# A change to a kernel

A Trainium2 kernel in Tile. Each change is traced through the code before it is run; then its result is given, and at the end why.

## The inputs

From the reference program:

~~~python
D_MODEL = 1024
BATCH = 1
SEQ = 512
DEPTH = 2
DEC_BATCH = 8
DEC_SEQ = 8
PAST_LEN = 256
PAGE_SIZE = 128
BRANCH_WIDTH = D_MODEL // 2
N_BRANCH = 3
S5_WIDTH = BRANCH_WIDTH
S5_GROUP = 16
S5_GROUPS = S5_WIDTH // S5_GROUP
S5_STATE = 64
FOX_HEAD_DIM = 64
FOX_HEADS = BRANCH_WIDTH // FOX_HEAD_DIM
FOX_WIDTH = FOX_HEADS * FOX_HEAD_DIM
Q_BLOCK = 128
SSD_WIDTH = BRANCH_WIDTH
SSD_HEAD_DIM = 64
SSD_HEADS = SSD_WIDTH // SSD_HEAD_DIM
SSD_GROUPS = 2
SSD_STATE = 128
SSD_CONV = 4
SSD_CHUNK = 128
SSD_CONV_DIM = SSD_WIDTH + 2 * SSD_GROUPS * SSD_STATE
D_IN = N_BRANCH * D_MODEL + S5_WIDTH + 3 * FOX_WIDTH + FOX_HEADS + SSD_WIDTH + SSD_CONV_DIM + SSD_HEADS
D_FF = ((8 * D_MODEL // 3 + 127) // 128) * 128
N_EXPERTS = 8
TOP_K = 2
D_FF_EXPERT = D_MODEL
N_DENSE = (DEPTH + 1) // 2
N_MOE = DEPTH // 2
ALPHA = (2 * DEPTH) ** 0.25
BETA = (8 * DEPTH) ** -0.25
LN_EPS = 1e-5
RMS_EPS = 1e-5
kernel_name = 'hybrid_s5_fox_ssd_decoder_step'
~~~

The reference program's inputs, by name, type and shape:

~~~text
x_prompt: float32 [1, 512, 1024]
x_sample: float32 [8, 8, 1024]
cache_k: float32 [2, 20, 128, 8, 64]
cache_v: float32 [2, 20, 128, 8, 64]
cache_logf: float32 [2, 20, 128, 8]
page_table: int32 [8, 2]
state_s5_re: float32 [2, 8, 32, 64]
state_s5_im: float32 [2, 8, 32, 64]
state_conv: float32 [2, 8, 3, 1024]
state_ssd: float32 [2, 8, 8, 64, 128]
w_in: float32 [2, 1024, 6672]
b_gate: float32 [2, 3, 1024]
b_fgate: float32 [2, 8]
s5_lam_re: float32 [2, 32, 64]
s5_lam_im: float32 [2, 32, 64]
s5_log_dt: float32 [2, 32]
s5_b_re: float32 [2, 32, 64, 16]
s5_b_im: float32 [2, 32, 64, 16]
s5_c_re: float32 [2, 32, 16, 64]
s5_c_im: float32 [2, 32, 16, 64]
s5_d: float32 [2, 512]
s5_w_glu: float32 [2, 512, 512]
s5_b_glu: float32 [2, 512]
ssd_conv_w: float32 [2, 4, 1024]
ssd_conv_b: float32 [2, 1024]
ssd_dt_bias: float32 [2, 8]
ssd_a_log: float32 [2, 8]
ssd_d: float32 [2, 8]
ssd_norm_w: float32 [2, 512]
w_branch_s5: float32 [2, 512, 1024]
w_branch_fox: float32 [2, 512, 1024]
w_branch_ssd: float32 [2, 512, 1024]
w_o: float32 [2, 1024, 1024]
ln1_g: float32 [2, 1024]
ln1_b: float32 [2, 1024]
ln2_g: float32 [2, 1024]
ln2_b: float32 [2, 1024]
ffn_w_gate: float32 [1, 1024, 2816]
ffn_w_up: float32 [1, 1024, 2816]
ffn_w_down: float32 [1, 2816, 1024]
moe_w_router: float32 [1, 1024, 8]
moe_b_router: float32 [1, 8]
moe_w_gate: float32 [1, 8, 1024, 1024]
moe_w_up: float32 [1, 8, 1024, 1024]
moe_w_down: float32 [1, 8, 1024, 1024]
~~~

## The kernel

This version passes the check below. Parts that the changes do not touch are left out, as marked.

~~~python
import math
from contextlib import ExitStack
import concourse.bass as bass
import concourse.tile as tile
from concourse import mybir
from concourse._compat import with_exitstack
F32 = mybir.dt.float32
F32R = mybir.dt.float32r
I32 = mybir.dt.int32
U32 = mybir.dt.uint32
AF = mybir.ActivationFunctionType
OP = mybir.AluOpType
AX = mybir.AxisListType
ET = mybir.EngineType
PSUM = bass.MemoryType.PSUM
DRAM = bass.MemoryType.DRAM
P = 128
D = 1024
NP_ = 512
NB, NS = 8, 8
T = NP_ + NB * NS
HF = T // 2
# ... lines 23 to 28 left out
NE, FE = 8, 1024
CAP = 192
FLAG, SLAG = 2, 1
@with_exitstack
def decoder_step(ctx, tc, A, O):
    nc = tc.nc
    act, dve, pool, pe, sp = nc.scalar, nc.vector, nc.gpsimd, nc.tensor, nc.sync
    consts = ctx.enter_context(tc.tile_pool(name="consts", bufs=1))
    wk = ctx.enter_context(tc.tile_pool(name="wk", bufs=2))
    ps = ctx.enter_context(tc.tile_pool(name="ps", bufs=1, space=PSUM))
    dr = ctx.enter_context(tc.tile_pool(name="dr", bufs=1, space=DRAM))
    xx = ctx.enter_context(ExitStack())
    xp_ = xx.enter_context(tc.tile_pool(name="xx", bufs=1))
    wp = xx.enter_context(tc.tile_pool(name="wp", bufs=2))
    ctx.enter_context(tc.manual_schedule(engines={ET.SP}))
    cur = {}
    def U(tag, shape, dt=F32, name="u"):
        return cur["pool"].tile(shape, dt, name=name, tag=tag, bufs=cur["bufs"][tag])
# ... lines 47 to 50 left out
    def phase(name, **bufs):
        st_ = ExitStack()
        cur["pool"] = st_.enter_context(tc.tile_pool(name=name, bufs=1, reuse_waits="tile"))
        cur["bufs"] = bufs
        return st_
    def W5(name="w"):
        return U("W", [P, 512], F32, name)
    def V5(name="v"):
        return wk.tile([P, 512], F32, name=name, tag="v5", bufs=4)
    def MM(n=HF, name="mm"):
        return ps.tile([P, 512], F32, name=name, tag="mm", bufs=2)
    def PX(name="px"):
        return ps.tile([P, 512], F32, name=name, tag="px", bufs=2)
    def PA(name="pa"):
        return ps.tile([P, 512], F32, name=name, tag="pa", bufs=1)
    def PF(name="pf"):
        return ps.tile([P, 512], F32, name=name, tag="pf", bufs=2)
    def P5(name="p5"):
        return ps.tile([P, 512], F32, name=name, tag="p5", bufs=1)
    def cp(out, in_):
        return act.activation(out, in_, AF.Copy)
    def mul(e, out, a, b):
        e.tensor_tensor(out, a, b, op=OP.mult)
    def add(e, out, a, b):
        e.tensor_tensor(out, a, b, op=OP.add)
    def sub(e, out, a, b):
        e.tensor_tensor(out, a, b, op=OP.subtract)
    def stt(out, a, s, b, op0, op1):
        dve.scalar_tensor_tensor(out, a, s, b, op0=op0, op1=op1)
    def split(hi, lo, src, scale=1.0):
# ... lines 81 to 87 left out
    def bc(ap, axis, n):
        u = ap.unsqueeze(axis)
        shp = list(u.shape)
        shp[axis] = n
        return u.to_broadcast(shp)
    def dexp(out, x, n):
        ki_ = wk.tile([P, 80], I32, name="eki", bufs=1)
        f = wk.tile([P, 3, 80], F32, name="ef", bufs=1)
# ... lines 96 to 107 left out
    pool.iota(jp, pattern=[[1, P]], base=0, channel_multiplier=-1)
# ... lines 109 to 115 left out
    ones = br[:, 0:P]
# ... lines 117 to 120 left out
    pool.iota(pidx, pattern=[[0, 1]], base=0, channel_multiplier=1)
# ... lines 122 to 126 left out
    pool.iota(lb, pattern=[[1, 8], [0, 8]], base=0, channel_multiplier=0)
# ... lines 128 to 140 left out
    pool.iota(e8, pattern=[[1, 8]], base=0, channel_multiplier=0)
# ... lines 142 to 144 left out
    tokid = consts.tile([P, 5], I32, name="tokid")
    pool.iota(tokid, pattern=[[P, 5]], base=0, channel_multiplier=1)
    dve.tensor_scalar(blkc, e8[:64], pb[:64], None, op0=OP.is_equal)
    qv = wk.tile([P, 512], I32, name="qv", tag="v5", bufs=4)[:64, 0:64]
    pool.iota(qv, pattern=[[8, 8], [1, 8]], base=0, channel_multiplier=-1)
# ... lines 150 to 154 left out
    eps = consts.tile([P, 2], F32, name="eps")
# ... lines 156 to 162 left out
    sp.dma_start(out=pgt, in_=pt_flat.unsqueeze(0).to_broadcast([P, 16]))
# ... lines 164 to 167 left out
        dve.tensor_tensor(t, t, pidx.to_broadcast([P, 16]), op=OP.add)
# ... lines 169 to 171 left out
    def tr(out, in_, n):
        pe.transpose(out, in_, ident[:n, :n])
    def load_x():
        xs = A["x_sample"].rearrange("b t d -> (b t) d")
        for i in range(5):
            n = P if i < 4 else 64
            src = A["x_prompt"][0, i * P:(i + 1) * P, :] if i < 4 else xs
            xt = U("A", [P, D], name="xt")
            sp.dma_start(out=xt[:n], in_=src)
            for k0 in (0, 4):
                pt = PX("xp")
                pv = pt.rearrange("p (k t) -> p k t", k=4)
# ... lines 184 to 187 left out
    WB = dict(pool=wp, wr=3, wh=4, wl=4)
    def wt_(shape, dt, tag):
        return WB["pool"].tile(shape, dt, name=tag, tag=tag, bufs=WB[tag])
    def wload(src, c0, ncol, kt):
        raw = wt_([P, 8, P], F32, "wr")
        sp.dma_start(out=raw[:, :kt, :ncol], in_=src[:, c0:c0 + ncol].rearrange("(k p) c -> p k c", p=P))
        return raw
    def wsplit(raw, ncol, kt):
        w = []
        for a in range(0, kt, 4):
            n = min(4, kt - a)
            hi = wt_([P, 4, P], F32R, "wh")
            lo = wt_([P, 4, P], F32R, "wl")
# ... lines 201 to 211 left out
    HS = (slice(0, HF), slice(HF, T))
    def colblocks(src, c0, ncol, kt, x, evac, by_half=False):
        for hs in (((0,), (1,)) if by_half else ((0, 1),)):
# ... lines 215 to 220 left out
    X = (xh, xl)
# ... lines 222 to 242 left out
    def s5_prep(l):
        e = dve
        lam = V5("lam")[:16, 0:256].rearrange("p (i n) -> p i n", i=2)
        for i, nm in enumerate(("s5_lam_re", "s5_lam_im")):
# ... lines 247 to 254 left out
        sp.dma_start(out=dl, in_=A["s5_d"][l].rearrange("(g c) -> g c", c=16))
        pt = P5()
# ... lines 257 to 266 left out
        lr, li, dt, th, mag, kf, r, rc, wv, sn, cs, ar, ai, nr, den, qr, qi, t1 = [sm[:, i] for i in range(18)]
# ... lines 268 to 285 left out
        for src, off, dst in ((r, 0.0, sn), (r, math.pi / 2, cs)):
# ... lines 287 to 322 left out
        for i, nm in enumerate(("s5_b_re", "s5_b_im")):
# ... lines 324 to 327 left out
        for i, nm in enumerate(("s5_c_re", "s5_c_im")):
# ... lines 329 to 331 left out
        pt = P5()
# ... lines 333 to 336 left out
        for i in range(2):
            t_ = V5("bbd").rearrange("p (g a c) -> p g a c", g=16, a=2)
# ... lines 339 to 342 left out
        for q in range(4):
# ... lines 344 to 347 left out
            t_ = t256[:, 0:4]
# ... lines 349 to 378 left out
            for a in range(2):
                g0 = a * 16 + q * 4
# ... lines 381 to 388 left out
    def s5_scan_and_out(l, us):
# ... lines 390 to 394 left out
        V = [UA([P, 16, 73], name=f"V{i}") for i in range(2)]
# ... lines 396 to 399 left out
        for i, nm in enumerate(("state_s5_re", "state_s5_im")):
# ... lines 401 to 409 left out
        for q in range(4):
            bm = UA([P, 4, 2, P], name="bmu")
            act.dma_start(out=bm, in_=BD[l][:, q * 4:q * 4 + 4])
            for i in range(2):
                pt = P5()
                pv = pt[:, :288].rearrange("p (g k) -> p g k", g=4)
# ... lines 416 to 449 left out
        for b in range(1, 8):
            C = [bc(V[i][:, :, 8 + b * 8], 2, 7) for i in range(2)]
# ... lines 452 to 485 left out
        for q in range(4):
# ... lines 487 to 489 left out
            for a in range(2):
# ... lines 491 to 493 left out
                pv = pt[:, :288].rearrange("p (g k) -> p g k", g=4)
# ... lines 495 to 537 left out
    class V2:
        def __init__(self, ts):
            self.ts = ts
# ... lines 541 to 546 left out
    prm = [consts.tile([P, 104], F32, name=f"prm{l}") for l in range(2)]
    tokp = [consts.tile([P, 32], F32, name=f"tokp{l}") for l in range(2)]
    R_BG, R_L1G, R_L1B, R_L2G, R_L2B, R_CW, R_CB, R_GLU, R_NW = 0, 24, 32, 40, 48, 56, 88, 96, 100
    def load_params(l):
        rows = V5("prow")[:104, 0:P]
        for nm, r0, n in (("b_gate", R_BG, 24), ("ln1_g", R_L1G, 8), ("ln1_b", R_L1B, 8), ("ln2_g", R_L2G, 8),
                          ("ln2_b", R_L2B, 8), ("ssd_conv_w", R_CW, 32), ("ssd_conv_b", R_CB, 8),
                          ("s5_b_glu", R_GLU, 4), ("ssd_norm_w", R_NW, 4)):
# ... lines 555 to 558 left out
        pt = PX()
# ... lines 560 to 565 left out
        for i, nm in enumerate(("b_fgate", "ssd_dt_bias", "ssd_a_log", "ssd_d")):
# ... lines 567 to 570 left out
    def mixer(l):
        w_in = A["w_in"][l]
        raw = wload_fd(w_in)
# ... lines 574 to 576 left out
        mm3(o, w, 8, X, HS, m=16)
        for h in range(2):
            cp(fd[:, HS[h]], o[h])
        pt = PX()
        pv = pt[:, :80].rearrange("p (i c) -> p i c", c=16)
# ... lines 582 to 613 left out
        pt = PX()
        for j0 in (0, 4):
# ... lines 616 to 629 left out
        colblocks(w_in, C_U, 512, 8, X, ev_u, by_half=(l == 1))
# ... lines 631 to 638 left out
    def dense(src, c0, kt, x, hs=(0, 1)):
# ... lines 640 to 643 left out
    def kqv(l, w_in):
# ... lines 645 to 653 left out
        for j in range(4):
            cs = slice(j * P, (j + 1) * P)
# ... lines 656 to 675 left out
    def fox(l):
# ... lines 677 to 682 left out
        pt = PF()
# ... lines 684 to 687 left out
        pt = PF()
# ... lines 689 to 694 left out
        def front(hp, h, i):
# ... lines 696 to 703 left out
            hs = slice((h % 2) * 64, (h % 2) * 64 + 64)
# ... lines 705 to 708 left out
            s_ = W5("s")
# ... lines 710 to 717 left out
        def back(hp, h, i, s_):
# ... lines 719 to 721 left out
            hs = slice((h % 2) * 64, (h % 2) * 64 + 64)
# ... lines 723 to 747 left out
    def fox_sample(l):
# ... lines 749 to 754 left out
        off = lambda i: bass.IndirectOffsetOnAxis(ap=pgi[l][:, i:i + 1], axis=0)
# ... lines 756 to 763 left out
        def front(bp):
# ... lines 765 to 770 left out
            for k in range(4):
                for h2 in range(2):
                    hs = slice(h2 * 64, h2 * 64 + 64)
# ... lines 774 to 778 left out
            sc = ptS[:, :320]
            for e in range(2):
                b = 2 * bp + e
                kpg = []
                for g in range(2):
                    t_ = SW("kpg")
# ... lines 785 to 787 left out
                for i in range(2):
# ... lines 789 to 793 left out
                    t_ = SW("kk")
# ... lines 795 to 797 left out
                for k in range(4):
                    pe.matmul(se[:, 0:256], lhsT=qb[:, k * P + e * 64:k * P + e * 64 + 64],
                              rhs=kk[k // 2][:, (k % 2) * 256:(k % 2) * 256 + 256], start=(k == 0), stop=False,
                              skip_group_check=True)
                pe.matmul(se[:, 0:128], lhsT=lx[:, 2 * e], rhs=strict, start=False, stop=False, skip_group_check=True)
                pe.matmul(se[:, 0:256], lhsT=lx[:, 2 * e + 1], rhs=br[:, 128:384], start=False, stop=False,
                          skip_group_check=True)
# ... lines 805 to 817 left out
            s_ = SW("ss")
# ... lines 819 to 822 left out
        def back(bp, r_):
            s_, vpg = r_
# ... lines 825 to 841 left out
            for h2 in range(2):
                hs = slice(h2 * 64, h2 * 64 + 64)
# ... lines 844 to 846 left out
    def conv(l, w_in):
        pr = prm[l]
# ... lines 849 to 851 left out
        def ev_x(j, h, o):
            if h == 0:
                xpt[j] = wk.tile([P, 603], F32, name="xp", tag="xp", bufs=4)
# ... lines 855 to 866 left out
            t_ = wk.tile([P, T], F32, name="cvt", tag="xp", bufs=4)
# ... lines 868 to 878 left out
        for j0 in (0, 4):
            pt = PX()
            for j in range(4):
                tr(pt[:27, j * P:(j + 1) * P], co[:, j0 + j, :], P)
            t_ = SW("cvo")
            cp(t_[:27], pt[:27])
            pool.dma_start(out=O[7][l, 0, :, j0 * P:j0 * P + 512], in_=t_[0:3])
            pool.dma_start(out=O[14][l].rearrange("b j c -> (b j) c")[:, j0 * P:j0 * P + 512], in_=t_[3:27])
    def ssd(l):
        lf = S["lf"]
        adt = wk.tile([P, 5, 8], F32, name="adt", bufs=1)
        mul(dve, adt, lf[:, :, 1, :], bc(tokp[l][:, 16:24], 1, 5))
        pt = PX()
        for i, m in enumerate((tri, strict, ones)):
# ... lines 893 to 895 left out
        pt = PX()
        for i, m in enumerate((tri_b, strict_b)):
# ... lines 898 to 900 left out
        hsrc = A["state_ssd"][l].rearrange("b (a h) p n -> a (h p) b n", h=2)
        h0s = [U("T", [P, 2, 8, P], name="h0s") for g in range(2)]
# ... lines 903 to 908 left out
        for i in range(5):
            n = P if i < 4 else 64
            ts = slice(i * P, i * P + n)
# ... lines 912 to 918 left out
            pt = PX()
            for j in range(4):
                tr(pt[:n, j * P:(j + 1) * P], XC(j), P)
            xd, xdd, bt, yt = SW("xd"), SW("xdd"), SW("bt"), SW("yt")
            mul(dve, v8(xd[:n]), v8(pt[:n]), bc(dt[:n, i], 2, 64))
            mul(dve, v8(yt[:n]), v8(pt[:n]), bc(tokp[l][:n, 24:32], 2, 64))
            mul(pool, v8(xdd[:n]), v8(xd[:n]), bc(es[:n], 2, 64))
            pt = PX()
            for g in range(2):
                tr(pt[:n, g * P:(g + 1) * P], XC(4 + g), P)
# ... lines 929 to 932 left out
            mul(dve, gm, pt[:n, 256:512].rearrange("p (g l) -> p g l", g=2)[:, :, :n], bc(mtri[:n, :n], 1, 2))
            yd = P5("yd")
            for g in range(2):
                ma = SW("ma")
                mav = ma[:n].rearrange("p (h s) -> p h s", h=4)[:, :, :n]
                mul(pool, mav, bc(mstr[:n, :n], 1, 4), bc(adt[:n, i, g * 4:g * 4 + 4], 2, n))
                pd = PX()
# ... lines 940 to 945 left out
                mul(dve, mtv, mtv, bc(gm[:, g], 1, 4))
# ... lines 947 to 950 left out
            if i:
# ... lines 952 to 959 left out
                mul(dve, v8(dx[:n]), v8(yo[:n]), bc(ea[:n], 2, 64))
                add(dve, yt[:n], yt[:n], dx[:n])
            pt = PX()
            ptv = pt.rearrange("p (j t) -> p j t", j=4)
            for j in range(4):
                tr(ptv[:, j, :n], yt[:n, j * P:(j + 1) * P], n)
# ... lines 966 to 968 left out
            if i < 4:
                pt = PX()
# ... lines 971 to 976 left out
                else:
                    mul(dve, v8(sn), v8(st), bc(ex[:, 2, i], 2, 64))
                    add(dve, sn, sn, pt)
                st = sn
            if i == 3:
                pt = PX()
                for j in range(4):
                    tr(pt[:, j * P:(j + 1) * P], st[:, j * P:(j + 1) * P], P)
                t_ = SW("sto")
                cp(t_, pt)
                pool.dma_start(out=O[8][l, 0].rearrange("(a h) p n -> (h p) a n", h=2),
# ... lines 988 to 994 stand in the diff
            t_ = wk.tile([P, HF], F32, name="zt_", tag="h288", bufs=4)
            act.activation(t_, o, AF.Tanh, scale=0.5)
            stt(t_, t_, 1.0, o, OP.add, OP.mult)
            y_ = y2[j // 2][:, j % 2, HS[h]]
            mul(dve, y_, y_, t_)
        colblocks(w_in, C_Z, 512, 8, X, ev_z)
        yh = [U("C", [P, 2, T], F32R, name=f"ysh{i}") for i in range(2)]
# ... lines 1002 to 1011 stand in the diff
            for j in range(4):
                y_ = y2[j // 2][:, j % 2, HS[h]]
                mul(dve, y_, y_, rs)
                nw = pr[:, R_NW + j:R_NW + j + 1]
                act.activation(yh[j // 2][:, j % 2, HS[h]], y_, AF.Copy, scale=nw)
                stt(yl[j // 2][:, j % 2, HS[h]], y_, nw, yh[j // 2][:, j % 2, HS[h]].bitcast(F32), OP.mult, OP.subtract)
        return YV(yh, yl)
    def ssd_sample(l, adt, XC, xdd, bt, yo, h0s):
        adx = SW("adx")
        pool.tensor_copy(adx[:64].rearrange("p (h d) -> p h d", h=8), bc(adt[:64, 4, :], 2, 64))
        pt = PX()
# ... lines 1023 to 1027 left out
        for g in range(2):
# ... lines 1029 to 1031 left out
            pool.tensor_copy(bass.AP(tensor=cm.tensor, offset=cm.offset, ap=[cm.ap[0], [72, 8], [1, 8]]),
                             XC(6 + g).rearrange("p (b t) -> p b t", b=8))
            bmks = []
            for bh in range(2):
                bmk = SW("bmk")
                mul(pool, bmk[:64].rearrange("p (b n) -> p b n", b=4), bc(bt[:64, g * P:(g + 1) * P], 1, 4),
                    bc(blkc[:, bh * 4:bh * 4 + 4], 2, P))
                bmks.append(bmk)
            for q in range(2):
                hp = 2 * g + q
                t_ = h0s[g][:, q]
                for b4 in range(2):
                    pt = PX()
                    for e in range(4):
                        tr(pt[:, e * P:(e + 1) * P], t_[:, 4 * b4 + e, :], P)
# ... lines 1047 to 1052 left out
                for bh in range(2):
                    pt = PX()
                    pe.matmul(pt, lhsT=xdd[:64, hp * P:(hp + 1) * P], rhs=bmks[bh][:64], start=True, stop=True)
                    hv = t_[:, bh * 4:bh * 4 + 4, :]
                    mul(dve, hv, hv, bc(eto[:, hp, bh * 4:bh * 4 + 4], 2, P))
                    add(dve, hv, hv, pt.rearrange("p (b n) -> p b n", b=4))
                act.dma_start(out=hdst[hp], in_=t_)
    def wload_fd(w_in):
        raw = wt_([P, 8, P], F32, "wr")
        for i, c in enumerate((C_FG, C_DT)):
            sp.dma_start(out=raw[:, :, i * 8:(i + 1) * 8], in_=w_in[:, c:c + 8].rearrange("(k p) c -> p k c", p=P))
        return raw
    def gated(l, br_, j, yv):
        w_in = A["w_in"][l]
        wb = A[("w_branch_s5", "w_branch_fox", "w_branch_ssd")[br_]][l]
        o = dense(w_in, br_ * 1024 + j * P, 8, X)
        t = []
        for h in range(2):
            t.append(wk.tile([P, HF], F32, name="gt", tag="h288", bufs=4))
            c0 = R_BG + br_ * 8 + j
            act.activation(t[h], o[h], AF.Tanh, scale=0.5, bias=prm[l][:, c0:c0 + 1])
        o = dense(wb, j * P, 4, yv)
        for h in range(2):
            stt(t[h], t[h], 1.0, o[h], OP.add, OP.mult)
        return t
    def merge5(l, yv):
        for j in range(8):
            t = gated(l, 0, j, yv)
            for h in range(2):
                act.dma_start(out=MD[l][j, :, HS[h]], in_=t[h])
    def merge(l, yf, ys, mhl):
        for j in range(8):
            m5 = wk.tile([P, T], F32, name="m5", tag="xp", bufs=4)
            pool.dma_start(out=m5, in_=MD[l][j])
            for br_, y in ((1, yf), (2, ys)):
                t = gated(l, br_, j, y)
                for h in range(2):
                    add(dve, m5[:, HS[h]], m5[:, HS[h]], t[h])
            for h in range(2):
                split(mhl[0][:, j, HS[h]], mhl[1][:, j, HS[h]], m5[:, HS[h]])
    def load_yf(l):
        yh, yl = [[U("C", [P, 2, T], F32R, name=f"yf{q}{i}") for i in range(2)] for q in "hl"]
        for j in range(4):
            t = wk.tile([P, T], F32, name="yft", tag="xp", bufs=4)
            pool.dma_start(out=t, in_=FD[l][j])
            split(yh[j // 2][:, j % 2], yl[j // 2][:, j % 2], t)
        return YV(yh, yl)
    def hilo(y):
        yh = [UA([P, 2, T], F32R, name=f"yh{i}") for i in range(2)]
        yl = [UA([P, 2, T], F32R, name=f"yl{i}") for i in range(2)]
        for i in range(2):
            for k in range(2):
                split(yh[i][:, k], yl[i][:, k], y[i][:, k])
        return YV(yh, yl)
    def xsum(h, j):
# ... lines 1108 to 1145 stand in the diff
        hq = {}
        def front(f, hs):
            wg = wsplit(wload(wg_, f * P, P, 8), P, 8)
            og = [MM()[:, :HF] for h in hs]
            mm3(og, wg, 8, X, [HS[h] for h in hs])
            wu = wsplit(wload(wu_, f * P, P, 8), P, 8)
            ou = [PF()[:, :HF] for h in hs]
            mm3(ou, wu, 8, X, [HS[h] for h in hs])
            if f not in hq:
                hq[f] = U("H", [P, 2, T], F32R, name="hq")
            for h, g_, u_ in zip(hs, og, ou):
                sg = wk.tile([P, HF], F32, name="sg", tag="h288", bufs=4)
                act.activation(sg, g_, AF.Silu)
                mul(dve, sg, sg, u_)
                split(hq[f][:, 0, HS[h]], hq[f][:, 1, HS[h]], sg)
        class HV:
            def __init__(self, p_, f0):
                self.p, self.f0 = p_, f0
            def __getitem__(self, key):
                p_, k, s_ = key
                return hq[self.f0 + k][p_, self.p, s_]
        r = None
        for c, (f0, f1) in enumerate(((0, 8), (8, 15), (15, NF))):
            lead = 3 if c == 0 else 0
            for h in range(2 if lead else 0):
                for f in range(lead):
                    front(f, (h,))
            for f in range(f0 + lead, f1):
                front(f, (0, 1))
            if r is None:
# ... lines 1176 to 1181 stand in the diff
                        b = min(a + 8, f1)
                        w = wsplit(wload(wd_[a * P:b * P], j * P, P, b - a), P, b - a)
                        mm3(o, w, b - a, (HV(0, a), HV(1, a)), [HS[h] for h in hs], st=(a == f0), sp_=(b == f1))
                    for h, o_ in zip(hs, o):
                        r_ = r[j // 2][:, j % 2, HS[h]]
                        if c == 0:
# ... lines 1188 to 1203 stand in the diff
        s5_prep(0)
# ... lines 1205 to 1241 stand in the diff
        ix = sc[:, 80:120].bitcast(U32).rearrange("p (a b) -> p a b", a=5)
        for i in range(5):
            dve.max(mx[:, i], L[:, i])
            dve.max_index(ix[:, i], mx[:, i], L[:, i])
        ef = sc[:, 120:130].rearrange("p (a b) -> p a b", a=2)
        dve.tensor_copy(ef, ix[:, :, 0:2].rearrange("p i c -> p c i"))
        oh = sc[:, 130:210].rearrange("p (a b c) -> p a b c", a=2, b=5)
        for c in range(2):
            dve.tensor_tensor(oh[:, c], bc(e8f, 1, 5), bc(ef[:, c], 2, 8), op=OP.is_equal)
            dve.memset(oh[64:, c, 4], 0.0)
        cnt = sc[:, 210:250].rearrange("p (a b) -> p a b", a=5)
        add(dve, cnt, oh[:, 0], oh[:, 1])
        ls = sc[:, 250:298].rearrange("p (a b) -> p a b", a=6)
        dve.memset(ls[:, 0], 0.0)
        for i in range(5):
            add(dve, ls[:, i + 1], ls[:, i], cnt[:, i])
        pt = PX()
        pe.matmul(pt[:, :40], lhsT=bef, rhs=cnt, start=True, stop=False)
        pe.matmul(pt[:, :40], lhsT=ones, rhs=ls[:, 0:5], start=False, stop=True)
        pe.matmul(pt[:, 64:72], lhsT=ones, rhs=ls[:, 5], start=True, stop=True)
        tmp = sc[:, 298:378].rearrange("p (a b c) -> p a b c", a=2, b=5)
        rp = sc[:, 378:388].rearrange("p (a b) -> p a b", a=2)
# ... lines 1264 to 1285 stand in the diff
        dexp(de, de, 5)
# ... lines 1287 to 1321 stand in the diff
            for q in range(2):
                tr(pv[:, q, 0:P], g0[:, (k + q) * P:(k + q + 1) * P], P)
                tr(pv[:, q, P:CAP], g1[:64, (k + q) * P:(k + q + 1) * P], 64)
            split(xe[:, k:k + 2, 0], xe[:, k:k + 2, 1], pv)
        def mm2(o, w, x):
            for k in range(8):
                h_, l_ = w[k // 4]
                xf = x[:, k].rearrange("p a t -> p (a t)")
                if k < 7:
                    pe.matmul(o, lhsT=h_[:, k % 4, :], rhs=xf, start=(k == 0), stop=False)
                pe.matmul(o[:, 0:CAP], lhsT=l_[:, k % 4, :], rhs=x[:, k, 0], start=False, stop=False,
                          skip_group_check=True)
            pe.matmul(o, lhsT=h_[:, 3, :], rhs=xf, start=False, stop=True)
        def both(o, name):
            t = wk.tile([P, CAP], F32, name=name, tag="h288", bufs=4)
            cp(t, o[:, CAP:2 * CAP])
            add(dve, t, t, o[:, 0:CAP])
            return t
        he = U("HE", [P, 8, 2, CAP], F32R, name="he")
        for f in range(8):
            wg = wsplit(wload(wg_, f * P, P, 8), P, 8)
            og = MM()[:, :2 * CAP]
            mm2(og, wg, xe)
            wu = wsplit(wload(wu_, f * P, P, 8), P, 8)
            ou = PF()[:, :2 * CAP]
            mm2(ou, wu, xe)
            g_ = both(og, "eg")
            act.activation(g_, g_, AF.Silu)
# ... lines 1350 to 1356 stand in the diff
            mm2(o, w, he)
            y_ = both(o, "ey")
            pt = PX()
            tr(pt[:, 0:P], y_[:, 0:P], P)
# ... lines 1361 to 1404 stand in the diff
            ag = wk.tile([P, 4], F32, name="ag")
# ... lines 1406 to 1428 stand in the diff
        's5_b_im', 's5_c_re', 's5_c_im', 's5_d', 's5_w_glu', 's5_b_glu', 'ssd_conv_w', 'ssd_conv_b', 'ssd_dt_bias',
        'ssd_a_log', 'ssd_d', 'ssd_norm_w', 'w_branch_s5', 'w_branch_fox', 'w_branch_ssd', 'w_o', 'ln1_g', 'ln1_b',
        'ln2_g', 'ln2_b', 'ffn_w_gate', 'ffn_w_up', 'ffn_w_down', 'moe_w_router', 'moe_b_router', 'moe_w_gate',
        'moe_w_up', 'moe_w_down']
_OUTS = [(1, 512, 1024), (8, 8, 1024), (2, 1, 512, 8, 64), (2, 1, 512, 8, 64), (2, 1, 512, 8), (2, 1, 32, 64),
         (2, 1, 32, 64), (2, 1, 3, 1024), (2, 1, 8, 64, 128), (2, 8, 8, 8, 64), (2, 8, 8, 8, 64), (2, 8, 8, 8),
         (2, 8, 32, 64), (2, 8, 32, 64), (2, 8, 3, 1024), (2, 8, 8, 64, 128)]
def kernel(**inputs):
    import numpy as _np
    import concourse.bacc as _bacc
# ... lines 1439 to 1447 left out
    outs = [nc.dram_tensor(f"out_{i}_dram", s, F32, kind="ExternalOutput").ap() for i, s in enumerate(_OUTS)]
# ... lines 1449 to 1452 left out
~~~

## The check

Each version is built for the chip and then run in the instruction-level simulator with its race detector on. The run must end, and the outputs must be finite and agree with the reference within bounds. A version can fail by a data race, a semaphore race, a deadlock, NaN or inf, wrong values, a read of memory that it has not written, or a refusal by the build. The simulator fills memory that was never written with NaN and refuses most reads of bytes that still belong to an earlier tile. Tile gives a tile its slot at its first write; tiles of one tag take their slots in the order in which the code first writes them, while other ready work may be reordered; a deadlock over slots is found when the kernel is built.

## Change 1, to the kernel above

~~~diff
--- before.py
+++ after.py
@@ -988,7 +988,7 @@
                                in_=t_.rearrange("p (a n) -> p a n", a=4))
     def gate_z(l, w_in):
         pr = prm[l]
-        y2 = [U("Y", [P, 2, T], name=f"y2{i}") for i in range(2)]
+        y2 = [U("M", [P, 2, T], name=f"y2{i}") for i in range(2)]
         for j in range(4):
             pool.dma_start(out=y2[j // 2][:, j % 2], in_=YS[l][j])
         def ev_z(j, h, o):
@@ -1002,10 +1002,15 @@
         yl = [U("C", [P, 2, T], F32R, name=f"ysl{i}") for i in range(2)]
         for h in range(2):
             pt = PX()
+            s2 = U("L", [P, HF], F32, name="lns2")
             for j in range(4):
                 sq = wk.tile([P, HF], F32, name="sq", tag="h288", bufs=4)
                 act.activation(sq, y2[j // 2][:, j % 2, HS[h]], AF.Square)
-                pe.matmul(pt[:, :HF], lhsT=ones, rhs=sq, start=(j == 0), stop=(j == 3))
+                if j == 0:
+                    pool.tensor_copy(s2, sq)
+                else:
+                    add(pool, s2, s2, sq)
+            pe.matmul(pt[:, :HF], lhsT=ones, rhs=s2, start=True, stop=True)
             rs = wk.tile([P, HF], F32, name="rs", tag="h288", bufs=4)
             act.activation(rs, pt[:, :HF], AF.Sqrt, scale=0.25 / 512, bias=eps[:, 0:1])
             dve.reciprocal(rs, rs)
@@ -1108,38 +1113,77 @@
         t = wk.tile([P, HF], F32, name="xsum", tag="h288", bufs=4)
         add(pool, t, xh[:, j, HS[h]].bitcast(F32), xl[:, j, HS[h]].bitcast(F32))
         return t
-    def norm(r, h, pr, g0, b0, ecol, out):
-        R = lambda j: r[j // 2][:, j % 2, HS[h]]
-        pm = PX()
-        for j in range(8):
-            pe.matmul(pm[:, :HF], lhsT=ones, rhs=R(j), start=(j == 0), stop=(j == 7))
-        pv = PX()
-        for j in range(8):
-            stt(R(j), pm[:, :HF], -1.0 / 1024, R(j), OP.mult, OP.add)
-            sq = wk.tile([P, HF], F32, name="sq", tag="h288", bufs=4)
-            act.activation(sq, R(j), AF.Square)
-            pe.matmul(pv[:, :HF], lhsT=ones, rhs=sq, start=(j == 0), stop=(j == 7))
-        rs = wk.tile([P, HF], F32, name="rs", tag="h288", bufs=4)
-        act.activation(rs, pv[:, :HF], AF.Sqrt, scale=1.0 / 1024, bias=eps[:, ecol:ecol + 1])
-        dve.reciprocal(rs, rs)
-        for j in range(8):
-            mul(dve, R(j), R(j), rs)
-            act.activation(R(j), R(j), AF.Identity, scale=pr[:, g0 + j:g0 + j + 1], bias=pr[:, b0 + j:b0 + j + 1])
-            out(j, h, R(j))
+    def psum_(e, tiles, t):
+        e.tensor_tensor(t, tiles[0], tiles[1], op=OP.add)
+        for x in tiles[2:]:
+            e.tensor_tensor(t, t, x, op=OP.add)
+    class Norm:
+        def __init__(self, r, h):
+            self.R = lambda j: r[j // 2][:, j % 2, HS[h]]
+            self.h, self.j = h, 0
+            if h:
+                self.pm = PX()
+            else:
+                self.s = U("L", [P, HF], F32, name="lns")
+        def ready(self, j):
+            R = self.R
+            if self.h:
+                lo, self.j = self.j, (j - 1 if j < 7 else 8)
+                for k in range(lo, self.j):
+                    pe.matmul(self.pm[:, :HF], lhsT=ones, rhs=R(k), start=(k == 0), stop=(k == 7))
+            elif j == 1:
+                add(pool, self.s, R(0), R(1))
+            elif j > 1:
+                add(pool, self.s, self.s, R(j))
+        def finish(self, pr, g0, b0, ecol, out):
+            R, h = self.R, self.h
+            if h:
+                pm = self.pm
+            else:
+                pm = PX()
+                pe.matmul(pm[:, :HF], lhsT=ones, rhs=self.s, start=True, stop=True)
+                s2 = U("L", [P, HF], F32, name="lns2")
+            pv = PX()
+            for j in range(8):
+                stt(R(j), pm[:, :HF], -1.0 / 1024, R(j), OP.mult, OP.add)
+                sq = wk.tile([P, HF], F32, name="sq", tag="h288", bufs=4)
+                act.activation(sq, R(j), AF.Square)
+                if h:
+                    pe.matmul(pv[:, :HF], lhsT=ones, rhs=sq, start=(j == 0), stop=(j == 7))
+                elif j == 0:
+                    pool.tensor_copy(s2, sq)
+                else:
+                    add(pool, s2, s2, sq)
+            if not h:
+                pe.matmul(pv[:, :HF], lhsT=ones, rhs=s2, start=True, stop=True)
+            rs = wk.tile([P, HF], F32, name="rs", tag="h288", bufs=4)
+            act.activation(rs, pv[:, :HF], AF.Sqrt, scale=1.0 / 1024, bias=eps[:, ecol:ecol + 1])
+            dve.reciprocal(rs, rs)
+            for j in range(8):
+                mul(dve, R(j), R(j), rs)
+                g_, b_ = pr[:, g0 + j:g0 + j + 1], pr[:, b0 + j:b0 + j + 1]
+                if h and j % 2:
+                    dve.tensor_scalar(R(j), R(j), g_, b_, op0=OP.mult, op1=OP.add)
+                else:
+                    act.activation(R(j), R(j), AF.Identity, scale=g_, bias=b_)
+                out(j, h, R(j))
     def to_x(j, h, v):
         split(xh[:, j, HS[h]], xl[:, j, HS[h]], v)
-    def mixer_out(l, mhl, out):
+    def mixer_out(l, mhl, out, done):
         r = [U("C", [P, 2, T], name=f"r{i}") for i in range(4)]
         def ev(j, h, o):
             stt(r[j // 2][:, j % 2, HS[h]], xsum(h, j), 2 * ALPHA, o, OP.mult, OP.add)
         for h in range(2):
+            nrm = Norm(r, h)
             for j in range(8):
                 w = wsplit(wload(A["w_o"][l], j * P, P, 8), P, 8)
                 o = MM()[:, :HF]
                 mm3([o], w, 8, mhl, [HS[h]])
                 ev(j, h, o)
-            norm(r, h, prm[l], R_L1G, R_L1B, 1, out)
-        return r
+                nrm.ready(j)
+            nrm.finish(prm[l], R_L1G, R_L1B, 1, out)
+            if done:
+                done(r, h)
     def ffn():
         wg_, wu_, wd_ = A["ffn_w_gate"][0], A["ffn_w_up"][0], A["ffn_w_down"][0]
         NF = DFF // P
@@ -1176,6 +1220,7 @@
                 r = [U("R", [P, 2, T], name=f"rf{i}") for i in range(4)]
             last = f1 == NF
             for hs in (((0,), (1,)) if last else ((0, 1),)):
+                nrm = Norm(r, hs[0]) if last else None
                 for j in range(8):
                     o = [MM()[:, :HF] for h in hs]
                     for a in range(f0, f1, 8):
@@ -1188,16 +1233,18 @@
                             stt(r_, xsum(h, j), ALPHA, o_, OP.mult, OP.add)
                         else:
                             add(dve, r_, r_, o_)
+                    if last:
+                        nrm.ready(j)
                 if last:
-                    norm(r, hs[0], prm[0], R_L2G, R_L2B, 0, to_x)
+                    nrm.finish(prm[0], R_L2G, R_L2B, 0, to_x)
     MA = dict(A=7, K=4, S=12, T=2, W=8)
-    MB = dict(C=8, Y=2, M=8, W=3)
-    def mixer_end(l, out):
+    MB = dict(C=8, M=8, W=2, L=2, RW=1)
+    def mixer_end(l, out, done=None):
         yf = load_yf(l)
         ys = gate_z(l, A["w_in"][l])
         mhl = [V2([U("M", [P, 2, T], F32R, name=f"m{q}{i}") for i in range(4)]) for q in "hl"]
         merge(l, yf, ys, mhl)
-        return mixer_out(l, mhl, out)
+        mixer_out(l, mhl, out, done)
     load_params(0)
     with phase("mix0", **MA):
         load_x()
@@ -1205,37 +1252,62 @@
         mixer(0)
     with phase("mix0b", **MB):
         mixer_end(0, to_x)
-    with phase("ffn", A=5, H=10, R=4):
+    with phase("ffn", A=5, H=10, R=4, L=2):
         load_params(1)
         s5_prep(1)
         ffn()
     X1D = dr.tile([T, D], F32, name="X1D")
-    YB = dr.tile([NE * CAP, D], F32, name="YB")
+    X1C = dr.tile([T, D], F32, name="X1C")
+    YB = dr.tile([(NE - 1) * CAP, D], F32, name="YB")
+    YL = dr.tile([CAP, D], F32, name="YL")
     YO = dr.tile([NE * 2 * CAP, D], F32, name="YO")
     TL = dr.tile([NE * T, 1], I32, name="TL")
     M = {}
     def route_init():
-        z = wk.tile([P, 512], I32, name="tlz", tag="v5", bufs=4)[:, 0:36]
-        dve.memset(z, 0)
-        pool.dma_start(out=TL.rearrange("(p c) o -> p (c o)", p=P), in_=z)
+        M["wr"] = U("RW", [P, 8, 8], F32, name="rtw")
+        sp.dma_start(out=M["wr"], in_=A["moe_w_router"][0].rearrange("(k p) e -> p k e", p=P))
         brt = consts.tile([P, 8], F32, name="brt")
         sp.dma_start(out=brt, in_=A["moe_b_router"][0].unsqueeze(0).to_broadcast([P, 8]))
         M["brt"] = brt
+        M["rows"] = consts.tile([P, 3, 2, 5], I32, name="rrow")
+        M["wts"] = consts.tile([P, 4, 2, 5], F32, name="rwt")
+        M["tl"] = consts.tile([P, 2, 8], I32, name="rtl")
+        M["mci"] = consts.tile([P, 1], I32, name="rmci")
+        M["mrow"] = consts.tile([P, 5], I32, name="mrow")
+        M["mw"] = consts.tile([P, 5], F32, name="mw")
+    def route_half(r, h):
+        lg = wk.tile([P, T], F32, name="lg", tag="xp", bufs=4)
+        M["lg", h] = lg
+        o = MM()[:8, :HF]
+        for k in range(8):
+            pe.matmul(o, lhsT=M["wr"][:, k], rhs=r[k // 2][:, k % 2, HS[h]], start=(k == 0), stop=(k == 7))
+        cp(lg[:8, :HF], o)
+        if h:
+            route(r)
+        for i in ((0, 1), (2, 3, 4))[h]:
+            n = P if i < 4 else 64
+            t_ = U("C", [P, D], name="x1t")
+            for j0 in (0, 4):
+                pt = PF()
+                for j in range(4):
+                    k = j0 + j
+                    tr(pt[:n, j * P:(j + 1) * P], r[k // 2][:, k % 2, i * P:i * P + n], P)
+                cp(t_[:n, j0 * P:j0 * P + 512], pt[:n])
+            for d_ in (X1D, X1C):
+                act.dma_start(out=d_[i * P:i * P + n], in_=t_[:n])
     def route(r):
-        raw = wload(A["moe_w_router"][0], 0, 8, 8)
-        lg = wk.tile([P, T], F32, name="lg", tag="xp", bufs=4)
-        for h in range(2):
-            o = MM()[:8, :HF]
-            for k in range(8):
-                pe.matmul(o, lhsT=raw[:, k, :8], rhs=r[k // 2][:, k % 2, HS[h]], start=(k == 0), stop=(k == 7))
-            cp(lg[:8, HS[h]], o)
+        sc = U("C", [P, 432], name="rsc")
         pt = PX()
-        sc = W5("rsc")
         L = sc[:, 0:40].rearrange("p (a b) -> p a b", a=5)
         dve.memset(L, 0.0)
+        lg = wk.tile([P, T], F32, name="lga", tag="xp", bufs=4)
+        cp(lg[:8, 256:288], M["lg", 0][:8, 256:288])
+        cp(lg[:8, 288:384], M["lg", 1][:8, 0:96])
         for i in range(5):
             n = P if i < 4 else 64
-            tr(pt[:n, i * 8:(i + 1) * 8], lg[:8, i * P:i * P + n], 8)
+            src = M["lg", 0][:8, i * P:i * P + n] if i < 2 else lg[:8, 256:384] if i == 2 else \
+                M["lg", 1][:8, i * P - HF:i * P - HF + n]
+            tr(pt[:n, i * 8:(i + 1) * 8], src, 8)
         add(dve, L[:, 0:4], pt[:, 0:32].rearrange("p (i e) -> p i e", i=4), bc(M["brt"], 1, 4))
         add(dve, L[:64, 4], pt[:64, 32:40], M["brt"][:64])
         mx = sc[:, 40:80].rearrange("p (a b) -> p a b", a=5)
@@ -1264,22 +1336,38 @@
         for c in range(2):
             mul(dve, tmp[:, c], pt[:, :40].rearrange("p (i e) -> p i e", i=5), oh[:, c])
         dve.tensor_reduce(rp.rearrange("p c i -> p (c i)"), tmp.rearrange("p c i e -> p (c i) e"), axis=AX.X, op=OP.add)
-        rows = consts.tile([P, 3, 2, 5], I32, name="rrow")
-        wts = consts.tile([P, 3, 2, 5], F32, name="rwt")
+        oht = U("W", [P, 2, 5, 8], F32R, name="oht")
+        tokf = sc[:, 420:425]
+        dve.tensor_copy(tokf, tokid)
+        for c in range(2):
+            mul(dve, oht[:, c], oh[:, c], bc(tokf, 2, 8))
+        io = U("W", [P, CAP], F32, name="io")
+        pool.iota(io.bitcast(I32), pattern=[[1, CAP]], base=0, channel_multiplier=0)
+        pool.tensor_copy(io, io.bitcast(I32))
+        pl = PX()
+        n_ = 0
+        for c in range(2):
+            for i in range(5):
+                s_ = wk.tile([P, CAP], F32R, name="rsel", tag="h288", bufs=4)
+                (dve, dve)[i % 2].tensor_scalar(s_, io, rp[:, c, i:i + 1], None, op0=OP.is_equal)
+                pe.matmul(pl[:, 0:8], lhsT=s_[:, 0:P], rhs=oht[:, c, i], start=(n_ == 0), stop=False,
+                          skip_group_check=True)
+                pe.matmul(pl[:CAP - P, 8:16], lhsT=s_[:, P:CAP], rhs=oht[:, c, i], start=False, stop=(n_ == 9),
+                          skip_group_check=True)
+                n_ += 1
+        tl = M["tl"]
+        dve.tensor_copy(tl[:, 0], pl[:, 0:8])
+        dve.tensor_copy(tl[:CAP - P, 1], pl[:CAP - P, 8:16])
+        mc = sc[:, 425:426]
+        dve.tensor_reduce(mc, pt[:, 64:72], axis=AX.X, op=OP.max)
+        dve.tensor_copy(M["mci"], mc)
+        rows, wts = M["rows"], M["wts"]
         tq = sc[:, 400:410].rearrange("p (a b) -> p a b", a=2)
         stt(rows[:, 0], ef, float(T), rp, OP.mult, OP.add)
         dve.tensor_scalar(wts[:, 1], rp, float(CAP), None, op0=OP.is_lt)
         dve.tensor_scalar(wts[:, 2], rp, float(CAP), None, op0=OP.is_ge)
-        dve.tensor_scalar(tq, rp, CAP - 1.0, None, op0=OP.min)
-        stt(rows[:, 1], ef, float(CAP), tq, OP.mult, OP.add)
         dve.tensor_scalar(tq, rp, float(-CAP), 0.0, op0=OP.add, op1=OP.max)
         stt(rows[:, 2], ef, 2.0 * CAP, tq, OP.mult, OP.add)
-        row = rows[:, 0]
-        mc = consts.tile([P, 1], F32, name="rmc")
-        dve.tensor_reduce(mc, pt[:, 64:72], axis=AX.X, op=OP.max)
-        mci = consts.tile([P, 1], I32, name="rmci")
-        dve.tensor_copy(mci, mc)
-        M["maxcnt"] = mci
         wt = wts[:, 0]
         de = sc[:, 410:415]
         sub(dve, de, mx[:, :, 1], mx[:, :, 0])
@@ -1287,35 +1375,30 @@
         dve.tensor_scalar(wt[:, 0], de, 1.0, None, op0=OP.add)
         dve.reciprocal(wt[:, 0], wt[:, 0])
         mul(dve, wt[:, 1], de, wt[:, 0])
-        for q in (1, 2):
-            mul(dve, wts[:, q], wts[:, q], wt)
-        for c in range(2):
-            for i in range(5):
-                n = P if i < 4 else 64
-                pool.indirect_dma_start(out=TL, out_offset=bass.IndirectOffsetOnAxis(ap=row[:n, c, i:i + 1], axis=0),
-                                        in_=tokid[:n, i:i + 1], in_offset=None)
-        for i in range(5):
-            n = P if i < 4 else 64
-            for j0 in (0, 4):
-                pt = PX()
-                for j in range(4):
-                    k = j0 + j
-                    tr(pt[:n, j * P:(j + 1) * P], r[k // 2][:, k % 2, i * P:i * P + n], P)
-                t_ = W5("x1t")
-                cp(t_[:n], pt[:n])
-                pool.dma_start(out=X1D[i * P:i * P + n, j0 * P:j0 * P + 512], in_=t_[:n])
-        tl = consts.tile([P, 2, 8], I32, name="rtl")
-        tlv = TL.rearrange("(e s) o -> s (e o)", e=NE)
-        pool.dma_start(out=tl[:, 0], in_=tlv[0:P])
-        pool.dma_start(out=tl[:64, 1], in_=tlv[P:CAP])
-        M.update(rows=rows, wts=wts, tl=tl)
-    def expert(e, c, tl0, tl1, dst, r0):
-        wg_, wu_, wd_ = A["moe_w_gate"][0, e], A["moe_w_up"][0, e], A["moe_w_down"][0, e]
-        xe = U("XE", [P, 8, 2, CAP], F32R, name="xe")
-        g0, g1 = U("G", [P, D], name="g0"), U("G", [P, D], name="g1")
+        mul(dve, wts[:, 2], wts[:, 2], wt)
+        mul(dve, wt, wts[:, 1], wt)
+        dve.tensor_scalar(wts[:, 3], ef, NE - 1.0, None, op0=OP.is_equal)
+        mul(dve, wts[:, 3], wts[:, 3], wts[:, 1])
+        sub(dve, wts[:, 1], wts[:, 1], wts[:, 3])
+        mul(dve, tq, rp, wts[:, 3])
+        add(dve, tq[:, 0], tq[:, 0], tq[:, 1])
+        dve.tensor_copy(M["mrow"], tq[:, 0])
+        stt(tq, ef, float(CAP), rp, OP.mult, OP.add)
+        mul(dve, tq, tq, wts[:, 1])
+        dve.tensor_copy(rows[:, 1], tq)
+        mul(dve, wts[:, 1], wts[:, 1], wt)
+        mul(dve, wts[:, 3], wts[:, 3], wt)
+        add(dve, M["mw"], wts[:, 3, 0], wts[:, 3, 1])
+    def gather(tl0, tl1, tag="G"):
+        g0, g1 = U(tag, [P, D], name="g0"), U(tag, [P, D], name="g1")
         pool.indirect_dma_start(out=g0, out_offset=None, in_=X1D, in_offset=bass.IndirectOffsetOnAxis(ap=tl0, axis=0))
         pool.indirect_dma_start(out=g1[:64], out_offset=None, in_=X1D,
                                 in_offset=bass.IndirectOffsetOnAxis(ap=tl1, axis=0))
+        return g0, g1
+    def expert(e, g, dst, r0):
+        wg_, wu_, wd_ = A["moe_w_gate"][0, e], A["moe_w_up"][0, e], A["moe_w_down"][0, e]
+        xe = U("XE", [P, 8, 2, CAP], F32R, name="xe")
+        g0, g1 = g
         for k in range(0, 8, 2):
             pt = PX()
             pv = pt[:, :2 * CAP].rearrange("p (k t) -> p k t", k=2)
@@ -1350,7 +1433,7 @@
             u_ = both(ou, "eu")
             mul(dve, g_, g_, u_)
             split(he[:, f, 0], he[:, f, 1], g_)
-        y0, y1 = U("G", [P, D], name="y0"), U("G", [P, D], name="y1")
+        y0, y1 = U("YT", [P, D], name="y0"), U("YT", [P, D], name="y1")
         for j in range(8):
             w = wsplit(wload(wd_, j * P, P, 8), P, 8)
             o = MM()[:, :2 * CAP]
@@ -1361,44 +1444,61 @@
             tr(pt[:64, P:2 * P], y_[:, P:CAP], P)
             cp(y0[:, j * P:(j + 1) * P], pt[:, 0:P])
             dve.tensor_copy(y1[:64, j * P:(j + 1) * P], pt[:64, P:2 * P])
-        pool.dma_start(out=dst[bass.ds(r0, P)], in_=y0)
-        pool.dma_start(out=dst[bass.ds(r0 + P, CAP - P)], in_=y1[:64])
+        act.dma_start(out=dst[bass.ds(r0, P)], in_=y0)
+        act.dma_start(out=dst[bass.ds(r0 + P, CAP - P)], in_=y1[:64])
     def overflow():
-        cnt = nc.values_load(M["maxcnt"][0:1, 0:1], min_val=0, max_val=T)
+        cnt = nc.values_load(M["mci"][0:1, 0:1], min_val=0, max_val=T)
         with tc.If(cnt > CAP):
+            z = U("CX", [P, D], name="tlz")[:, 0:36].bitcast(I32)
+            dve.memset(z, 0)
+            pool.dma_start(out=TL.rearrange("(p c) o -> p (c o)", p=P), in_=z)
+            for c in range(2):
+                for i in range(5):
+                    n = P if i < 4 else 64
+                    off = bass.IndirectOffsetOnAxis(ap=M["rows"][:n, 0, c, i:i + 1], axis=0)
+                    pool.indirect_dma_start(out=TL, out_offset=off, in_=tokid[:n, i:i + 1], in_offset=None)
             with tc.For_i(0, NE) as e:
                 for c in range(2):
                     ti = wk.tile([P, 2], I32, name="ti", bufs=1)
                     r0 = e * T + (c + 1) * CAP
                     pool.dma_start(out=ti[:, 0:1], in_=TL[bass.ds(r0, P)])
                     pool.dma_start(out=ti[:64, 1:2], in_=TL[bass.ds(r0 + P, CAP - P)])
-                    expert(e, c + 1, ti[:, 0:1], ti[:64, 1:2], YO, e * (2 * CAP) + c * CAP)
+                    expert(e, gather(ti[:, 0:1], ti[:64, 1:2], "CX"), YO, e * (2 * CAP) + c * CAP)
             for i in range(5):
                 n = P if i < 4 else 64
-                xt = U("G", [P, D], name="cx")
+                xt = U("CX", [P, D], name="cx")
                 sp.dma_start(out=xt[:n], in_=X1D[i * P:i * P + n])
                 for c in range(2):
-                    gt = U("G", [P, D], name="cg")
+                    gt = U("CX", [P, D], name="cg")
                     pool.indirect_dma_start(out=gt[:n], out_offset=None, in_=YO,
                                             in_offset=bass.IndirectOffsetOnAxis(ap=M["rows"][:n, 2, c, i:i + 1], axis=0))
                     act.activation(gt[:n], gt[:n], AF.Copy, scale=M["wts"][:n, 2, c, i:i + 1])
                     stt(xt[:n], gt[:n], 1.0 / ALPHA, xt[:n], OP.mult, OP.add)
-                sp.dma_start(out=X1D[i * P:i * P + n], in_=xt[:n])
-    def combine():
-        gb = [U("G", [P, D], name=f"lnb{i}") for i in range(2)]
-        for i, nm in enumerate(("ln2_g", "ln2_b")):
-            sp.dma_start(out=gb[i], in_=A[nm][1].unsqueeze(0).to_broadcast([P, D]))
-        row, wt = M["rows"][:, 1], M["wts"][:, 1]
+                sp.dma_start(out=X1C[i * P:i * P + n], in_=xt[:n])
+    def combine_start():
+        rows, wts = M["rows"], M["wts"]
         for i in range(5):
             n = P if i < 4 else 64
-            xt = U("G", [P, D], name="cx")
-            sp.dma_start(out=xt[:n], in_=X1D[i * P:i * P + n])
+            M["cx", i] = xt = U("CX", [P, D], name="cx")
+            act.dma_start(out=xt[:n], in_=X1C[i * P:i * P + n])
             act.activation(xt[:n], xt[:n], AF.Copy, scale=ALPHA)
             for c in range(2):
                 gt = U("G", [P, D], name="cg")
                 pool.indirect_dma_start(out=gt[:n], out_offset=None, in_=YB,
-                                        in_offset=bass.IndirectOffsetOnAxis(ap=row[:n, c, i:i + 1], axis=0))
-                stt(xt[:n], gt[:n], wt[:n, c, i:i + 1], xt[:n], OP.mult, OP.add)
+                                        in_offset=bass.IndirectOffsetOnAxis(ap=rows[:n, 1, c, i:i + 1], axis=0))
+                act.activation(gt[:n], gt[:n], AF.Copy, scale=wts[:n, 1, c, i:i + 1])
+                add(pool, xt[:n], xt[:n], gt[:n])
+    def combine():
+        lb_ = U("XE", [P, 2, D], name="lnb")
+        for i, nm in enumerate(("ln2_g", "ln2_b")):
+            act.dma_start(out=lb_[:, i], in_=A[nm][1].unsqueeze(0).to_broadcast([P, D]))
+        for i in range(5):
+            n = P if i < 4 else 64
+            xt = M["cx", i]
+            gt = U("G", [P, D], name="cg")
+            pool.indirect_dma_start(out=gt[:n], out_offset=None, in_=YL,
+                                    in_offset=bass.IndirectOffsetOnAxis(ap=M["mrow"][:n, i:i + 1], axis=0))
+            stt(xt[:n], gt[:n], M["mw"][:n, i:i + 1], xt[:n], OP.mult, OP.add)
             bs = wk.tile([P, 2, 6], F32, name="bs")
             for c in range(2):
                 dve.bn_stats(bs[:n, c], xt[:n, c * 512:(c + 1) * 512])
@@ -1406,23 +1506,33 @@
             dve.bn_aggr(ag[:n, 0:2], bs[:n])
             act.activation(ag[:n, 2:3], ag[:n, 1:2], AF.Sqrt, bias=eps[:n, 0:1])
             dve.reciprocal(ag[:n, 2:3], ag[:n, 2:3])
-            dve.tensor_scalar(xt[:n], xt[:n], ag[:n, 0:1], ag[:n, 2:3], op0=OP.subtract, op1=OP.mult)
-            mul(dve, xt[:n], xt[:n], gb[0][:n])
-            add(dve, xt[:n], xt[:n], gb[1][:n])
+            stt(ag[:n, 3:4], ag[:n, 0:1], -1.0, ag[:n, 2:3], OP.mult, OP.mult)
+            act.activation(xt[:n], xt[:n], AF.Identity, scale=ag[:n, 2:3], bias=ag[:n, 3:4])
+            for c in range(2):
+                cs = slice(c * 512, c * 512 + 512)
+                mul((dve, pool)[c], xt[:n, cs], xt[:n, cs], lb_[:n, 0, cs])
+                add((dve, pool)[c], xt[:n, cs], xt[:n, cs], lb_[:n, 1, cs])
             o = O[0][0, i * P:(i + 1) * P] if i < 4 else O[1].rearrange("b t d -> (b t) d")
             sp.dma_start(out=o, in_=xt[:n])
-    route_init()
     with phase("mix1", **MA):
         mixer(1)
     with phase("mix1b", **MB):
-        r = mixer_end(1, lambda j, h, v: None)
-        route(r)
+        route_init()
+        mixer_end(1, lambda j, h, v: None, route_half)
     xx.close()
-    with phase("moe", XE=2, HE=2, G=8):
-        WB.update(pool=cur["pool"], wr=5, wh=10, wl=10)
+    mw = ctx.enter_context(tc.tile_pool(name="moew", bufs=1))
+    WB.update(pool=mw, wr=5, wh=10, wl=10)
+    with phase("moe", XE=2, HE=2, G=4, YT=2, CX=5):
+        tls = lambda e: (M["tl"][:, 0, e:e + 1], M["tl"][:64, 1, e:e + 1])
+        nxt = gather(*tls(0))
+        overflow()
         for e in range(NE):
-            expert(e, 0, M["tl"][:, 0, e:e + 1], M["tl"][:64, 1, e:e + 1], YB, e * CAP)
-        overflow()
+            g = nxt
+            if e < NE - 1:
+                nxt = gather(*tls(e + 1))
+            else:
+                combine_start()
+            expert(e, g, *((YB, e * CAP) if e < NE - 1 else (YL, 0)))
         combine()
 _INS = ['x_prompt', 'x_sample', 'cache_k', 'cache_v', 'cache_logf', 'page_table', 'state_s5_re', 'state_s5_im',
         'state_conv', 'state_ssd', 'w_in', 'b_gate', 'b_fgate', 's5_lam_re', 's5_lam_im', 's5_log_dt', 's5_b_re',
~~~

### Trace

Step 1. The hunks in order.
- gate_z: `y2` moves from tag Y to tag M. Squares are summed on `pool` into `s2` (tag L, [P,288]), then one ones-matmul goes into a PX bank.
- `norm` becomes `psum_` (no call is printed) and class `Norm`. Half 0 sums on `pool` into `lns` (tag L). Half 1 holds a PX bank `self.pm` and feeds it inside `ready(j)`.
- `mixer_out` calls `nrm.ready(j)` after each `ev` and takes a `done` callback. `ffn` does the same in its last chunk.
- MB drops Y, W goes 3 to 2, and L=2, RW=1 are added. The ffn phase gains L=2.
- New DRAM tiles X1C and YL. YB shrinks by one expert.
- Routing is split by halves: `RW`, `rsc` in C, one-hot matmuls for the token list, `wts` of four planes, `mrow`, `mw`.
- `gather` moves ahead of `expert`. Outputs get tag YT, and the overflow and combine tiles get CX. `combine_start` is new, and the order of overflow and experts is swapped. The weight pool becomes `moew`.

Step 2. gate_z. Tag M has 8 slots. `y2` takes two, then `mhl` takes 4+4 = 10 first writes in all. The last two `mhl` tiles need the slots of `y2`. The last readers of `y2` are the `act.activation` and `stt` that fill `yh` and `yl`, before `merge`. Merging writes `mhl` tiles in j order, each after reading ys, so no reader of `y2` lies behind a write of `mhl`. The sum has j=0 as a copy and j=1..3 as adds, so `s2` is fully written before `rhs=s2`. `pool` touches only SBUF here (`sq`, `s2`), and the Trainium skill page on PSUM bars GpSimd only from PSUM. L sees two `lns2` tiles here, one per half. This hunk holds.

Step 3. Norm, half 0. `ready(0)` does nothing. `ready(1)` writes `self.s` from R(0) and R(1), both written by `ev` at j=0 and 1. `ready(2)` to `ready(7)` add R(j). After the loop all eight are in. `finish` makes one matmul from `self.s` into `pm`, and the `s2` sum starts with a copy. L=2 holds `lns` and `lns2`. Sound.

Step 4. Norm, half 1, by hand. The line is:
`lo, self.j = self.j, (j - 1 if j < 7 else 8)`
followed by `for k in range(lo, self.j)`. It starts from `self.j = 0`.
- j=0: lo = 0, self.j = -1. range(0,-1) is empty.
- j=1: lo = -1, self.j = 0. range(-1,0) gives k = -1.
- j=2: lo = 0, self.j = 1. k = 0.
- j=3: k = 1.
- j=6: lo = 4, self.j = 5. k = 4.
- j=7: lo = 5, self.j = 8. k = 5, 6, 7.

Thus k runs 0..7 once each, plus one extra trip with k = -1. Is there anything to stop it? No clamp with `max` is printed; the range is used as it stands.

Step 5. What does k = -1 read? `self.R = lambda j: r[j // 2][:, j % 2, HS[h]]`. In Python, -1 // 2 is -1 and -1 % 2 is 1. So R(-1) is r[-1][:, 1, HS[1]], which with four tiles is `r[3][:, 1, 288:576]`, the same bytes as R(7). Is R(7) written for half 1 when `ready(1)` is issued? In `mixer_out`, half 1, `ev(j, h, o)` has run for j = 0 and 1 only, writing `r[0][:, 0..1, 288:576]`. R(7) of half 1 is written by `ev` at j=7, six trips later. The half-0 pass wrote `r[3][:, 1, 0:288]`, never the columns 288:576. So the matmul's moving operand is 288 columns that the tile `r[3]` has not had written.

Step 6. What lies in those bytes in mix0b? `r` is tag C with 8 slots. `load_yf` uses four and gate_z's `yh`, `yl` four, so the four `r` tiles are the ninth to twelfth first writes and reuse slots of yf or ysh/ysl tiles. Those earlier tiles, [P,2,T], covered the same columns. The read therefore meets bytes still belonging to an earlier tile, which the stated simulator refuses. Could reordering move the later write ahead? Tracking follows program order: the j=7 `stt` comes after this matmul and must wait for it as a write after a read. No schedule fills the bytes first.

Step 7. Does the extra product alter values? Its flag is `start=(k == 0)`, False. The next matmul, k=0, has start=True, and the Trainium skill page on PSUM says such a matmul clears the written bits of the zero region and overwrites. So the rubbish sum would be discarded in arithmetic; the value of `pm` would be right. That clears wrong values, but not the read, which occurs before k=0.

Step 8. Does it also occur elsewhere? In `ffn`, the last chunk: `r` tag R tiles are written for both halves at c=0 (`r is None`, hs=(0,1)), so R(7) of half 1 holds the partial sum there. That read meets written bytes, and its sum is discarded in arithmetic. The layer-1 `mixer_out` repeats the fault. The first meeting is mix0b, before ffn.

Step 9. Could the build stop earlier? PX has two banks. `pm` is held through half 1's loop, whose products use MM, and `finish` takes the second for `pv`. In `route`, `pt` and `pl` are the two PX tiles; the transposes use PF. No cycle appears. In route_half, `r` keeps four C slots, while x1t ×2, rsc and x1t fill the rest. Later x1t tiles can use the slots of the first two once their stores finish.

Step 10. Space. MB loses two Y tiles (9216 bytes) and, in mix1b, 4608 bytes of W (three slots of 2048 to two of 768), and gains L (2304) and RW (256), so it falls. In moe, G 8 becomes G 4 + YT 2 + CX 5, which is 12288 bytes more; moe plus moew comes to 155648 bytes, against about 208 KiB usable with wk and consts beside it. The sizes of several consts are on lines left out, so the full total cannot be formed.

Step 11. The routing half. Columns 256:384 for i=2 are copied into `lga` from lg0 256:288 and lg1 0:96; i=3 reads lg1 96:224 and i=4 224:288. All are written. For the last expert, rows in YB are masked to 0 by `mul(dve, tq, tq, wts[:, 1])`, and the largest index 6*192+191 = 1343 lies inside 1344 rows. `mrow` is at most 191, inside YL's 192.

Step 12. The moe order. `gather(0)` takes two G slots and `gather(e+1)` two more. `combine_start` reads YB rows of experts 0..6 after their writes in program order, and X1C after `overflow`. CX has five tiles for i=0..4. `lb_` takes 8192 bytes of a 12288-byte XE slot. No fault is found here.

Step 13. Weighing. The only certain fault is k = -1 in `ready(1)` of half 1, met on every schedule in mix0b. It reads `r[3][:, 1, 288:576]` six trips before its write, over bytes of an older C tile. Since k=0 restarts the bank, neither wrong values nor a NaN in the output would come first. The forecast is a refused read of memory that the tile has not written.

Verdict before the run: it reads memory that it has not written, or goes out of bounds (chance of passing: 4 in 100).

### Result

The version read memory that it had not written, or went out of bounds.

~~~text
RuntimeError: Attempt to read data for sbuf tensor r3_8261 (id: 942) accessed memory that's potentially conflicting with
  - yfh1_6241 (line 46, id: 710)
~~~

## Trying a fix

Steps 4 to 6 found this: the message's `r3` is the tile of `R(-1)`, and `yfh1` is the tag C tile from `load_yf` whose bytes it inherited. The upper bound in `ready` must never fall below zero, so `self.j` cannot start a range at -1.

~~~diff
--- before.py
+++ after.py
@@ -1129,5 +1129,5 @@
             R = self.R
             if self.h:
-                lo, self.j = self.j, (j - 1 if j < 7 else 8)
+                lo, self.j = self.j, (max(j - 1, 0) if j < 7 else 8)
                 for k in range(lo, self.j):
                     pe.matmul(self.pm[:, :HF], lhsT=ones, rhs=R(k), start=(k == 0), stop=(k == 7))
~~~

With the clamp, `ready(0)` and `ready(1)` issue nothing, j = 2 to 6 feed k = 0 to 4, and j = 7 feeds 5 to 7. Each column block is written by the evacuation before its matmul. The patch adds no tile and no matmul. The remaining risk is a fault further on in the new routing, expert or combine code, which the first run never reached; its printed indices, masks and slot counts show none. Chance of passing: 83 in 100.

The patched version passed the check.

The pass confirms the cause and cures the fault: the clamp removes the stray matmul and adds no wait (the patched version was not run on a chip). It gives up nothing; the lagged sums of half 1 stay. `mixer_out` and the last chunk of `ffn` share `ready`, so no other place needs mending. The run covers the other hunks only together and proves none of them alone; the body of `tc.If(cnt > CAP)` in `overflow` runs only where an expert draws more than `CAP` tokens, and nothing printed shows that one did.

## Why change 1 failed

The rule comes from the stated check: bytes that a tile has not yet written still belong to the slot's earlier tile, and most reads of them, this matmul's among them, are refused even when the product is discarded later. Before the change, `norm` ran after the whole `j` loop, so all eight blocks of a half were written before its first matmul; moving the matmuls into the loop took that order away, so the stray index -1 met a block not yet written.

On a chip (not run) only the checker objects. The extra matmul has `start` False, and k=0 on the same columns has `start` True. By the Trainium skill's page on PSUM, that clears the bits and overwrites, and matmuls complete in program order.

The trace in hindsight. Step 4 decided it by running the range by hand, and steps 5 and 6 followed the index to its unwritten columns; these hold.

Step 9 is false in "`pt` and `pl` are the two PX tiles": `route` calls `PX()` three times, for the logits `pt`, the count `pt` and `pl`. Its "the transposes use PF" holds only for `route_half`: the logit transposes in `route` write the first PX `pt`. Step 1 is too broad in "the overflow and combine tiles get CX": the `gt` tiles of `combine_start` and `combine` stay in tag G, and `lb_` takes tag XE. The forecast rests on none of these.

The repeat in `ffn` from step 8 goes with the same repair. The pass of the patched version settles, for the checker, the doubts about slots, space and the expert order. Step 10 left its total open because of left-out lines.

To carry over. When a loop's work is made to lag behind its producer by an index such as `j - 1`, write out the first two trips: a negative bound can make Python indexing read the last tile before it is written.
